# A change to a kernel

A Trainium2 kernel in raw Bass for eight cores. Each change is traced through the code before it is run; then its result is given, and at the end why.

## The inputs

From the reference program:

~~~python
D_MODEL = 2048
BATCH = 4
SEQ = 2048
DEPTH = 2
DEC_BATCH = 32
DEC_SEQ = 1
PAST_LEN = 16384
MIX_WIDTH = D_MODEL
ATTN_WIDTH = MIX_WIDTH // 2
GM_WIDTH = MIX_WIDTH - ATTN_WIDTH
HEAD_DIM = 64
N_HEADS = ATTN_WIDTH // HEAD_DIM
N_KV_HEADS = N_HEADS // 4
GQA_GROUP = N_HEADS // N_KV_HEADS
WINDOW = 128
ROPE_THETA = 10000.0
CHUNK = 128
GM_HEADS = 8
GM_HD = GM_WIDTH // GM_HEADS
D_FF = 11 * D_MODEL // 4
CONV_W = 3
KV_WIDTH = N_KV_HEADS * HEAD_DIM
IN_COLS = ATTN_WIDTH + 2 * KV_WIDTH + 2 * GM_WIDTH
EPS = 1e-6
NEG = -1e30
def setup_inputs(seed: int = 0) -> dict:
    key = jax.random.key(seed)
    ks = jax.random.split(key, 24)
    nrm = lambda k, shape, s: jax.random.normal(k, shape, dtype=jnp.float32) * s
    D = D_MODEL
    return {
        "x_prompt": nrm(ks[0], (BATCH, SEQ, D), 1.0),
        "x_sample": nrm(ks[1], (DEC_BATCH, DEC_SEQ, D), 1.0),
        "cache_k": nrm(ks[2], (DEPTH, DEC_BATCH, WINDOW, N_KV_HEADS, HEAD_DIM), 1.0),
        "cache_v": nrm(ks[3], (DEPTH, DEC_BATCH, WINDOW, N_KV_HEADS, HEAD_DIM), 1.0),
        "state_conv": nrm(ks[4], (DEPTH, DEC_BATCH, CONV_W - 1, D_FF), 1.0),
        "c_prompt": nrm(ks[5], (BATCH, D), 1.0),
        "c_sample": nrm(ks[6], (DEC_BATCH, D), 1.0),
        "w_ada": nrm(ks[7], (DEPTH, D, 6 * D), 0.3 * D ** -0.5),
        "b_ada": nrm(ks[8], (DEPTH, 6 * D), 0.02),
        "g_norm1": 1.0 + nrm(ks[9], (DEPTH, D), 0.02),
        "g_norm2": 1.0 + nrm(ks[10], (DEPTH, D), 0.02),
        "w_in": nrm(ks[11], (DEPTH, D, IN_COLS), D ** -0.5),
        "gm_gain": 1.0 + nrm(ks[12], (DEPTH, GM_WIDTH), 0.02),
        "gm_ws": nrm(ks[13], (DEPTH, GM_HEADS, CHUNK, CHUNK), CHUNK ** -0.5),
        "gm_bs": 1.0 + nrm(ks[14], (DEPTH, GM_HEADS, CHUNK), 0.02),
        "sinks": nrm(ks[15], (DEPTH, N_HEADS), 1.0),
        "w_out": nrm(ks[16], (DEPTH, MIX_WIDTH, D), MIX_WIDTH ** -0.5),
        "w_gate": nrm(ks[17], (DEPTH, D, D_FF), D ** -0.5),
        "w_up": nrm(ks[18], (DEPTH, D, D_FF), D ** -0.5),
        "conv_w": nrm(ks[19], (DEPTH, CONV_W, D_FF), CONV_W ** -0.5),
        "conv_b": nrm(ks[20], (DEPTH, D_FF), 0.02),
        "w_down": nrm(ks[21], (DEPTH, D_FF, D), D_FF ** -0.5),
        "g_final": 1.0 + nrm(ks[22], (D,), 0.02),
    }
~~~

## The kernel

This version passes the check below. Parts that the changes do not touch are left out, as marked.

~~~python
import contextlib
import numpy as np
import concourse.bass as bass
import concourse.mybir as mybir
from concourse.bass_utils import run_bass_kernel_spmd
F32 = mybir.dt.float32
BF16 = mybir.dt.bfloat16
AF = mybir.ActivationFunctionType
ALU = mybir.AluOpType
AX = mybir.AxisListType
D = 2048
NCH = 16
DFF = 5632
NFF = 44
SG = 4
C0 = 124
X0 = 252
PC = 1408
HW = PC - C0 + SG
XW = PC - X0 + SG
# ... lines 21 to 27 left out
ROW = XW * 4
LAYER = [dict(kb=1, qb=2, o0=252, n0=252, f0=254, cut=[252, 640, 1026, 1412], fcut=[254, 640, 1026, 1412]),
         dict(kb=2, qb=3, o0=382, n0=382, f0=384, cut=[382, 727, 1070, 1412], fcut=[384, 727, 1070, 1412])]
def pairs(cut):
    return list(zip(cut[:-1], cut[1:]))
TABLE = [("cT", 80), ("b", 192), ("g", 80), ("cw", 264), ("cb", 88), ("sk", 32), ("skr", 4), ("w00", 16), ("flag", 1),
         ("cos", 13 * 32), ("sin", 13 * 32), ("nsin", 13 * 32)]
TAB = {}
_o = 0
for _n, _w in TABLE:
    TAB[_n] = (_o, _w)
    _o += _w
TABW = _o
TABLE_B = [("ident", 128), ("ones", 128), ("mean", 128), ("mask", 512), ("smask", 136), ("tri", 128), ("bs", 256)]
TABB = {}
_o = 0
for _n, _w in TABLE_B:
    TABB[_n] = (_o, _w)
# ... lines 46 to 52 stand in the diff
        nq, ng = 12 - LAYER[l]["qb"], 12 - LAYER[l]["kb"]
        out += [("kv", l, 0)]
        for t in range(2 * nq + 4):
            if t in (0, nq):
# ... lines 57 to 63 stand in the diff
            if l == 0 and t in ADA_STEPS:
                out += [("ada", 0, 16 + ADA_STEPS.index(t))]
        out += [("u", l, 1), ("u", l, 2)]
        out += [("ada", 0, j) for j in (32, 33)] if l == 0 else []
        out += [("u", l, 3)]
        out += [("ada", 0, j) for j in (34, 35)] if l == 0 else []
        for j in range(4):
            out += [("oa", l, j)]
            out += [("ada", 0, 36 + j)] if l == 0 else []
        out += [("og", l, j) for j in range(4)]
        for fc in range(NFF):
            out += [("gu", l, fc)]
            if 4 <= fc < NFF - 4 and fc % 2 == 0:
                out += [("dn", l, fc // 4 - 1, (fc % 4) // 2)]
            out += [("ada", l, j) for j in ada_late(fc)]
            if l == 0:
                out += [("ada", 1, j) for j in ada_beside(fc)]
# ... lines 81 to 90 left out
SLABS = slab_list()
SLAB = {k: s for s, k in enumerate(SLABS)}
class Counts:
# ... lines 94 to 96 left out
    def sem(self, name):
        if name not in self.handle:
            self.handle[name] = self.es.enter_context(self.nc.semaphore(name))
            self.n[name] = 0
        return self.handle[name]
    def up(self, name, key=None, by=1):
        sem = self.sem(name)
        self.n[name] += by
        self.now[name, key] = self.n[name]
        return sem, by
    def at(self, name, key=None):
        sem = self.sem(name)
        return sem, (self.noted[name, key] if self.noted is not None else 1)
def slab_homes(noted):
    home, before, when = [], [], {}
    inside = [None] * (NS + 2 * FAR)
    for s, key in enumerate(SLABS):
        l, homes = int(s >= SLAB["kv", 1, 0]), range(NS)
# ... lines 115 to 120 left out
        if SLAB["gu", l, 0] <= s < SLAB["dn", l, 9, 0]:
            homes = range(NS + FAR)
        elif SLAB["kv", l, 0] <= s < SLAB["u", l, 0]:
            homes = list(range(NS)) + [NS + FAR, NS + FAR + 1]
        if noted is None:
            q = s % NS
        else:
            q = min(homes, key=lambda i: -1 if inside[i] is None else noted["order", when.get(inside[i], inside[i])])
        home.append(q)
        before.append(inside[q])
        inside[q] = s
    return home, before
def emit(nc, es, noted):
    def din(name, shape):
        return nc.dram_tensor(name, list(shape), F32, kind="ExternalInput").ap()
    def dout(name, shape):
        return nc.dram_tensor(name, list(shape), F32, kind="ExternalOutput").ap()
    w_all = din("w_all", [len(SLABS), 128, 4096])
    x0_d = din("x0", [128, NCH, X0 - C0])
    x_d = din("x", [128, NCH, XW])
# ... lines 141 to 158 left out
    x_keep = nc.dram_tensor("x_keep", [128, NCH, XW], F32, kind="Internal").ap()
    T = Counts(nc, es, noted)
    up, at = T.up, T.at
    pe, act, dve, pool, sp = nc.tensor, nc.scalar, nc.vector, nc.gpsimd, nc.sync
    def sb(name, shape, dt=F32):
        return es.enter_context(nc.sbuf_tensor(name, list(shape), dt))
    x_at = -(-nc.sbuf_base // 32) * 32
    xT = sb("xT", [128, NCH, XW])
    hT = sb("hT", [128, NCH, HW], BF16)
    ring = [sb("ring%d" % i, [128, 4096], BF16) for i in range(NS)]
# ... lines 169 to 178 left out
    def place(name, off, shape, dt=F32):
        return nc.alloc_sbuf_tensor_at(name, list(shape), dt, offset=stage0 + off)
    ring += [place("far%d" % i, 22432 + 8192 * i, [128, 4096], BF16) for i in range(FAR)]
    def place_away(name, off, shape, dt=F32):
        size = int(np.prod(shape[1:])) * (4 if dt == F32 else 2)
        assert off + size <= NCH * ROW, off + size
        return nc.alloc_sbuf_tensor_at(name, list(shape), dt, offset=x_at + off)
    ring += [place_away("away%d" % i, 8192 * i, [128, 4096], BF16) for i in range(FAR)]
    def tab(name, a=0, b=None):
        o, w = TAB[name]
        return table[:, o + a:o + (w if b is None else b)]
    def tabb(name, a=0, b=None):
        o, w = TABB[name]
        return tableb[:, o + a:o + (w if b is None else b)]
# ... lines 193 to 198 left out
    at_bank = {}
    def nxt():
        b = turn[0]
        turn[0] = (b + 1) % around[0]
        return b
    home, before = slab_homes(noted)
    nth = [1 + home[:s].count(home[s]) for s in range(len(SLABS))]
    finished = [0]
    def done(s, name, key):
        T.now["order", s] = finished[0]
        T.now["done", s] = (name, key)
        finished[0] += 1
    def pool_slab(s):
        if before[s] in [("far", 0), ("far", 1)]:
            nm = (before[s][1], 1)
# ... lines 214 to 220 stand in the diff
                pool.wait_ge(*at(part))
        elif before[s] is not None:
            pool.wait_ge(*(at(*noted["done", before[s]]) if noted is not None else at("ada_mm", 0)))
        pool.dma_start(out=ring[home[s]][:, :], in_=w_all[s]).then_inc(T.sem("slab%d_in" % home[s]), 16)
    def all_kept(engine):
        for part in ("x_kept0", "x_kept1", "x_kept2"):
            engine.wait_ge(*at(part))
        engine.wait_ge(*at("x_kept3", 3))
    def pe_slab(s):
        pe.wait_ge(T.sem("slab%d_in" % home[s]), 16 * nth[s])
    def slab(s, k):
        return ring[home[s]][:, :].rearrange("p (k n) -> p k n", k=k)
    hc = lambda g: g - C0
    xc = lambda g: g - X0
    def pe_ada(l, j):
        s = SLAB["ada", l, j]
        b = nxt()
        at_bank["ada", l, j] = b
        pe_slab(s)
        pe.wait_ge(*at(*busy[b]))
        v = slab(s, 16)
# ... lines 242 to 248 left out
    def dve_ada(l, j):
        b = at_bank["ada", l, j]
# ... lines 251 to 254 left out
                          op=ALU.add).then_inc(*up("ada_add", (l, j)))
    def dve_gain(l, pi):
        off = 16 if pi == 0 else 64
        for j in range(0, 16) if pi == 0 else range(24, 40):
            dve.wait_ge(*at("ada_add", (l, j)))
        dve.scalar_tensor_tensor(out=A5[:, 2 * l + pi, :, :], in0=modT[:, l, off:off + 16, :], scalar=1.0,
                                 in1=tab("g", (2 * pi + l) * 16, (2 * pi + l) * 16 + 16).unsqueeze(2).to_broadcast(
                                     [128, 16, 5]), op0=ALU.add, op1=ALU.mult).then_inc(*up("gain5", (l, pi)))
    NO = REGION - 24960
    sq = [place("sq%d" % i, NO + 3136 * i, [128, 4, 392], BF16) for i in range(2)]
    tn = [place("tn%d" % i, NO + 6272 + 6208 * i, [128, 4, 388]) for i in range(2)]
    rs = [place("rs%d" % i, NO + 18688 + 1568 * i, [128, 392]) for i in range(4)]
    x0 = place("x0", 0, [128, NCH, 128])
    TILES = {(0, 0): [(C0, X0)] + pairs(LAYER[0]["cut"]), (0, 1): pairs(LAYER[0]["cut"]), (1, 0): pairs(LAYER[0]["cut"]),
             (1, 1): pairs(LAYER[1]["cut"]), (2, 0): pairs(LAYER[1]["fcut"])}
# ... lines 270 to 276 stand in the diff
    def x_cols(nm, n, c4):
        a, b = TILES[nm][n]
        if a < X0:
            return x0[:, 4 * c4:4 * c4 + 4, :]
        return xT[:, 4 * c4:4 * c4 + 4, xc(a):xc(b)]
    def norm_act_square(nm, n, c4, ready):
        a, b = TILES[nm][n]
        for name, key in ready:
            act.wait_ge(*at(name, key))
        old = prior(nm, n, 2 - c4)
        if old:
            act.wait_ge(*at("nrm_mm", old))
        act.activation(out=sq[c4 % 2][:, :, 0:b - a], in_=x_cols(nm, n, c4), func=AF.Square).then_inc(
            *up("nrm_sq", (nm, n, c4)))
    def norm_pe_mean(nm, n, c4):
        a, b = TILES[nm][n]
        if c4 == 0:
            at_bank["nrm", nm, n] = 7
            pe.wait_ge(*at(*busy[7]))
        pe.wait_ge(*at("nrm_sq", (nm, n, c4)))
        for j in range(4):
            ins = pe.matmul(bank[7][:, 0:b - a], mean, sq[c4 % 2][:, j, 0:b - a], start=(c4 == 0 and j == 0),
                            stop=(c4 == 3 and j == 3))
        ins.then_inc(*up("nrm_mm", (nm, n, c4)))
        busy[7] = ("nrm_sqrt", (nm, n))
    def norm_act_root(nm, n):
        a, b = TILES[nm][n]
        act.wait_ge(*at("nrm_mm", (nm, n, 3)))
        act.activation(out=rs[n][:, 0:b - a], in_=bank[at_bank["nrm", nm, n]][:, 0:b - a], func=AF.Sqrt,
                       bias=eps[:, 0:1]).then_inc(*up("nrm_sqrt", (nm, n)))
    def norm_dve_root(nm, n):
        a, b = TILES[nm][n]
        dve.wait_ge(*at("nrm_sqrt", (nm, n)))
        dve.reciprocal(out=rs[n][:, 0:b - a], in_=rs[n][:, 0:b - a]).then_inc(*up("nrm_rs", (nm, n)))
    def norm_dve_step(nm, n, c4, h_free):
        l, pi = nm
        a, b = TILES[nm][n]
        w, last = b - a, b == PC + SG
        sh = 0 if pi == 0 else 48
        p = w - SG if last else w
        if c4 == 0:
            dve.wait_ge(*at("nrm_rs", (nm, n)))
            dve.wait_ge(*at(*h_free))
# ... lines 320 to 326 stand in the diff
                          op=ALU.mult).then_inc(*up("nrm_t", (nm, n, c4)))
        if last:
            dve.wait_ge(*at("nrm_t", (nm, n, c4)))
            ch = 4 * c4 + 3
            dve.tensor_scalar(out=hT[:, ch, hc(a):hc(a) + p], in0=t[:, 3, 0:p], scalar1=A5[:, 2 * l + pi, ch, 0:1],
                              scalar2=modT[:, l, sh + ch, 0:1], op0=ALU.mult, op1=ALU.add)
            dve.tensor_tensor(out=t[:, :, p:w], in0=t[:, :, p:w], in1=A5[:, 2 * l + pi, 4 * c4:4 * c4 + 4, 1:5],
                              op=ALU.mult).then_inc(*up("nrm_ts", (nm, c4)))
            dve.wait_ge(*at("nrm_ts", (nm, c4)))
            dve.tensor_tensor(out=hT[:, 4 * c4:4 * c4 + 4, hc(PC):hc(PC) + SG], in0=t[:, :, p:w],
                              in1=modT[:, l, sh + 4 * c4:sh + 4 * c4 + 4, 1:5], op=ALU.add).then_inc(
                *up("h_dve", (nm, n, c4)))
    def norm_dve_flag(nm):
        dve.wait_ge(*at("h_act", (nm, 0, 3)))
        dve.tensor_scalar(out=hT[:, :, hc(382):hc(384)], in0=hT[:, :, hc(382):hc(384)], scalar1=tab("flag"),
                          scalar2=None, op0=ALU.mult).then_inc(*up("h_flag", nm))
    def norm_act_step(nm, n, c4, h_free):
        l, pi = nm
        a, b = TILES[nm][n]
        last = b == PC + SG
# ... lines 347 to 353 stand in the diff
            ch = 4 * c4 + j
            ins = act.activation(out=hT[:, ch, hc(a):hc(a) + p], in_=tn[c4 % 2][:, j, 0:p], func=AF.Identity,
                                 bias=modT[:, l, sh + ch, 0:1], scale=A5[:, 2 * l + pi, ch, 0:1])
        ins.then_inc(*up("h_act", (nm, n, c4)))
    def beside_pe(nm, k):
        if k:
            norm_pe_mean(nm, (k - 1) // 4, (k - 1) % 4)
    def beside_act(nm, k, ready, step):
        n, j = divmod(k, 4)
        if k < 12:
            norm_act_square(nm, n, j, ready)
        if n and j == 0:
            norm_act_root(nm, n - 1)
        if n == 3:
            for c4 in range(4):
# ... lines 369 to 372 left out
    def beside_dve(nm, k, step):
        n, j = divmod(k, 4)
        if n == 3:
            norm_dve_root(nm, 2)
            for c4 in range(4):
                step(2, c4)
        elif n and j:
            if j == 1:
                norm_dve_root(nm, n - 1)
            for c4 in ((0,), (1, 2), (3,))[j - 1]:
                step(n - 1, c4)
        elif n == 2 and nm[1] == 1:
            norm_dve_flag(nm)
    def pe_h(nm, n):
        pe.wait_ge(*at("h_act", (nm, n, 3)))
        if nm == (0, 0) or n == len(TILES[nm]) - 1:
            pe.wait_ge(*at("h_dve", (nm, n, 3)))
        if nm[1] == 1 and n == 0:
            pe.wait_ge(*at("h_flag", nm))
    def tile_of(nm, g):
# ... lines 393 to 407 stand in the diff
            if n == 0:
                act.wait_ge(*at("x_in%d" % c4))
            if i >= 2:
                act.wait_ge(*at("nrm_mm", (nm, turns[i - 2][1], turns[i - 2][0])))
            act.activation(out=sq[i % 2][:, :, 0:b - a], in_=x_cols(nm, n, c4), func=AF.Square).then_inc(
                *up("nrm_sq", (nm, n, c4)))
        def pe_mean(i):
            c4, n = turns[i]
            a, b = TILES[nm][n]
            q = 4 + n
            pe.wait_ge(*at("nrm_sq", (nm, n, c4)))
            for j in range(4):
                ins = pe.matmul(bank[q][:, 0:b - a], mean, sq[i % 2][:, j, 0:b - a], start=(c4 == 0 and j == 0),
                                stop=(c4 == 3 and j == 3))
            ins.then_inc(*up("nrm_mm", (nm, n, c4)))
            at_bank["nrm", nm, n] = q
            busy[q] = ("nrm_sqrt", (nm, n))
        def dve_pair(k):
            ch, last = 2 * k, k == 7
            dve.wait_ge(*at("ada_add", (0, k)))
            dve.scalar_tensor_tensor(out=A5[:, 0, ch:ch + 2, :], in0=modT[:, 0, 16 + ch:18 + ch, :], scalar=1.0,
                                     in1=tab("g", ch, ch + 2).unsqueeze(2).to_broadcast([128, 2, 5]), op0=ALU.add,
                                     op1=ALU.mult).then_inc(*up("gain2", k))
            for n in range(nt):
                a, b = TILES[nm][n]
                w, end = b - a, b == PC + SG
                p = w - SG if end else w
                i = nt * k + n
# ... lines 436 to 439 left out
                src = x0[:, ch:ch + 2, :] if a < X0 else xT[:, ch:ch + 2, xc(a):xc(b)]
                if k == 0:
                    dve.wait_ge(*at("nrm_rs", (nm, n)))
                dve.tensor_tensor(out=t[:, 0:2, 0:w], in0=src, in1=rs[n][:, 0:w].unsqueeze(1).to_broadcast([128, 2, w]),
                                  op=ALU.mult).then_inc(*up("nrm_t", (nm, n, k)))
                dve.wait_ge(*at("nrm_t", (nm, n, k)))
                if n == 0:
                    dve.wait_ge(*at("gain2", k))
                ins = dve.tensor_scalar(out=hT[:, ch + 1, hc(a):hc(a) + p], in0=t[:, 1, 0:p], scalar1=A5[:, 0, ch + 1, 0:1],
                                        scalar2=modT[:, 0, ch + 1, 0:1], op0=ALU.mult, op1=ALU.add)
                if end:
# ... lines 451 to 453 left out
                    ins = dve.tensor_tensor(out=hT[:, ch:ch + 2, hc(PC):hc(PC) + SG], in0=t[:, 0:2, p:w],
                                            in1=modT[:, 0, ch:ch + 2, 1:5], op=ALU.add)
                ins.then_inc(*up("h_dve", mark(i)))
        def act_pair(k):
            ch = 2 * k
            act.wait_ge(*at("gain2", k))
            for n in range(nt):
                a, b = TILES[nm][n]
                p = b - a - SG if b == PC + SG else b - a
                i = nt * k + n
                act.wait_ge(*at("nrm_t", (nm, n, k)))
                act.activation(out=hT[:, ch, hc(a):hc(a) + p], in_=tn[i % 2][:, 0, 0:p], func=AF.Identity,
                               bias=modT[:, 0, ch, 0:1], scale=A5[:, 0, ch, 0:1]).then_inc(*up("h_act", mark(i)))
        def mark(i):
            k, n = divmod(i, nt)
            return (nm, n, 3) if k == 7 else (nm, n, ("pair", k))
        def pe_side():
# ... lines 471 to 473 left out
            for k, j in enumerate(FIRST):
                pe_ada(0, j)
                if k < 4:
                    for n in range(nt):
                        pe_mean(nt * k + n)
            around[0] = 8
        def act_side():
# ... lines 481 to 484 left out
            for i in range(4 * nt):
                act_square(i)
            for n in range(nt):
                norm_act_root(nm, n)
            for k in range(8):
                act_pair(k)
        def dve_side():
# ... lines 492 to 497 left out
            for j in FIRST[:FREE]:
                dve_ada(0, j)
            for n in range(nt):
                norm_dve_root(nm, n)
            for k in range(8):
                for j in FIRST[max(2 * k, FREE):2 * k + 2]:
                    dve_ada(0, j)
                dve_pair(k)
        def pool_side():
            pool.dma_start(out=tableb[:, :], in_=tableb_d).then_inc(*up("tableb_in", None, 16))
            for j in FIRST:
                pool_slab(SLAB["ada", 0, j])
# ... lines 510 to 512 left out
    def mixing_memory(l):
        kb0 = LAYER[l]["kb"]
        groups = list(range(kb0, 11)) + ["s"]
        NG = len(groups)
        WX = PC + SG - LAYER[l]["o0"]
# ... lines 518 to 524 left out
        M.update(KT=mem("KT1", [128, 2, (11 - kb0) * 128], BF16), ksm=mem("ksm1", [128, 2, 8], BF16),
                 V=mem("V1", [128, 11 - kb0, 128], BF16), Vsm=mem("Vsm1", [128, 128], BF16),
                 P=[mem("Pr%d" % i, [128, 4, 256], BF16) for i in range(2)],
                 PT=[mem("PT%d" % i, [128, 8, 128], BF16) for i in range(2)])
        M["rows0"] = off[0] // ROW
        M.update(ggf=mem("ggf", [128, 1024]), ggs=mem("ggs", [SG, 1024]), gain=mem("gain_t", [128, 1024]))
        M["rows1"] = off[0] // ROW
        M.update(wm=mem("wm", [128, 8, 128], BF16), junk=mem("junk", [128, 512], BF16), ssq=mem("ssq", [128, NG, 2]),
                 rstd=mem("rstd", [128, NG, 2]), wsd=mem("wsd", [SG, 8, SG], BF16),
                 Gall=mem("Gall", [128, 8, NG, 128], BF16))
# ... lines 535 to 544 left out
    def pe_gate_unit(l, h, ti):
        s = SLAB["u", l, h // 2]
        a, z = pairs(LAYER[l]["cut"])[ti]
        if h % 2 == 0 and ti == 0:
            pe_slab(s)
        v = slab(s, 16)
# ... lines 551 to 559 left out
    def act_gate_unit(l, h, ti, A):
        a, z = pairs(LAYER[l]["cut"])[ti]
# ... lines 562 to 565 left out
    def attention(l):
        nm = (l, 0)
# ... lines 568 to 571 left out
        kvs = list(range(kb0, 11)) + ["small"]
        qs = list(range(qb0, 11)) + ["small"]
        nq = len(qs)
        WX = PC + SG - o0
# ... lines 576 to 593 left out
        hsq = mem("hsq", [128, NCH, 8], BF16)
        Qz = mem("Qz", [64, 2, 160], BF16)
        Qe = mem("Qe", [64, 2, 32], BF16)
        Ps = mem("Ps", [64, 136], BF16)
        PTs = mem("PTs", [128, 64], BF16)
        PTx = mem("PTx", [8, 64], BF16)
        st = [mem("st%d" % i, [128, 7, 4]) for i in range(3)]
        qb = [mem("qb%d" % i, [128, 512], BF16) for i in range(2)]
        qT = mem("qT", [128, 4, 128], BF16)
        spare = mem("spare", [128, 2])
        kf, ks_, vf, vs_ = [mem("st_" + c, [128, 128]) for c in ("kf", "ks", "vf", "vs")]
        assert offs[0] <= ACTA, offs[0]
        actA = place("actA_%d" % l, ACTA, [128, 8, WX], BF16)
        ac = lambda g: g - o0
        steps = 2 * nq + 4
# ... lines 609 to 615 stand in the diff
            return (p, n - 1) if n else (p - 1, nq - 2) if p else None
        def rope_index(kind, b):
            if b != "small":
                return b - 1
            return 10 + l + (1 if kind == "q" else 0)
        def rows(b):
            return 8 if b == "small" else 128
        def kb_last(n):
            return max(k for k in range(len(kvs)) if k % KB == n % KB)
        def pe_kv(p, n):
            s = SLAB["kv", l, p]
            b = kvs[n]
            R = rows(b)
            q = nxt()
            at_bank["kv", p, n] = q
            if p == 0 and b != "small":
                pe_h(nm, tile_of(nm, 128 * b + 128))
            pe.wait_ge(*at(*busy[q]))
            v = slab(s, 16)
            if p == 0 and b == "small":
                pe.wait_ge(*at("h_small", l))
            cols = (lambda c: hsk[:, c, :]) if b == "small" else (lambda c: hT[:, c, hc(128 * b):hc(128 * b + 128)])
            for c in range(NCH):
                ins = pe.matmul(bank[q][0:R, 0:256], cols(c), v[:, c, :], start=(c == 0), stop=(c == NCH - 1))
            ins.then_inc(*up("kv_mm", (l, p, n)))
            done(s, "kv_mm", (l, p, n))
            busy[q] = ("v_copy", (l, p, n))
        def pe_ktr(p, n):
            b = kvs[n]
            R = rows(b)
            q = nxt()
            at_bank["ktr", p, n] = q
            pe.wait_ge(*at("k_rope", (l, p, n)))
            pe.wait_ge(*at(*busy[q]))
            for i in range(2):
                for par in range(2):
                    ins = pe.transpose(out=bankb[q][64 * par:64 * par + 64, i * 128:i * 128 + R],
                                       in_=kb[n % KB][0:R, i * 64:(i + 1) * 64], identity=ident[0:R, 0:R])
            ins.then_inc(*up("k_tr", (l, p, n)))
            busy[q] = ("k_T", (l, p, n))
        def pe_q(p, n):
# ... lines 657 to 662 left out
            for half in range(2):
                s = SLAB["q", l, p, half]
                if n == 0:
                    pe_slab(s)
                v = slab(s, 8)
# ... lines 668 to 694 left out
        def pe_scores(p, n):
            pe.wait_ge(*at("q_Ts" if qs[n] == "small" else "q_T", (l, p, n)))
            if qs[n] == "small":
                q = nxt()
                at_bank["s", p, n, 0] = q
                pe.wait_ge(*at("k_T", (l, p, len(kvs) - 1)))
                pe.wait_ge(*at("v_copy", (l, p, len(kvs) - 1)))
# ... lines 702 to 783 left out
        def pe_gv(ps, n):
# ... lines 785 to 789 left out
            g0 = hc(PC) if b == "s" else hc(128 * b)
            for half in range(2):
                s = SLAB["gv", l, ps, half]
                if n == 0:
                    pe_slab(s)
                v = slab(s, 8)
# ... lines 796 to 799 left out
                    done(s, "gv_mm", (l, ps, n))
            ins.then_inc(*up("gv_mm", (l, ps, n)))
            busy[q] = ("gv_gelu", (l, ps, n))
        def pe_side():
            around[0], turn[0] = 6, 0
            pe_slab(SLAB["kv", l, 0])
            early = 2 if l else 0
            if early:
                for t in range(6):
                    pe_kv(0, t)
                for t in range(early):
                    pe_q(0, t)
                for t in range(len(kvs)):
                    pe_ktr(0, t)
# ... lines 814 to 822 stand in the diff
                if inside(t - 2):
                    pe_qtr(*pn(t - 2))
                if early <= t and inside(t):
                    pe_q(*pn(t))
                if gv_at(t):
# ... lines 828 to 839 stand in the diff
                    pe_ptr(*pn(t - 3))
                if ada_at(t):
                    pe_ada(0, ada_at(t))
                if inside(t - 2):
                    pe_scores(*pn(t - 2))
            around[0] = 8
        def act_table(func):
            k = 0 if func == AF.Exp else 1
            act.activation(out=spare[:, k:k + 1], in_=eps[:, 0:1], func=func)
        def act_exp(p, n):
            if qs[n] == "small":
                q = at_bank["s", p, n, 0]
                s = st[2]
                act.wait_ge(*at("nm", (l, p, n, 1)))
                if p:
# ... lines 855 to 898 left out
        def act_o(p, n):
# ... lines 900 to 903 left out
            if b == "small":
# ... lines 905 to 907 left out
                act.activation(out=actA[:, 4 * p:4 * p + 4, ac(PC):ac(PC) + SG], in_=src[:, :, 4:8],
# ... lines 909 to 912 left out
        def act_kv(p, n):
            b = kvs[n]
            R = rows(b)
            q = at_bank["kv", p, n]
            act.wait_ge(*at("k_rope", (l, p, n)))
            dst = Vsm[p][0:8, :] if b == "small" else V[p][:, b - kb0, :]
            if l and p and n == 0:
                all_kept(act)
            if b in (10, "small"):
                f = vf if b == 10 else vs_
                if p:
                    act.wait_ge(*at("kv_out", (l, 0)))
                act.activation(out=f[0:R, :], in_=bank[q][0:R, 128:256], func=AF.Copy).then_inc(*up("v_f32", (l, p, n)))
            act.activation(out=dst, in_=bank[q][0:R, 128:256], func=AF.Copy).then_inc(*up("v_copy", (l, p, n)))
        def act_kT(p, n):
            b = kvs[n]
            R = rows(b)
            q = at_bank["ktr", p, n]
            act.wait_ge(*at("k_tr", (l, p, n)))
            dst = ksm[p][:, :, :] if b == "small" else KT[p][:, :, (b - kb0) * 128:(b - kb0 + 1) * 128]
            act.activation(out=dst, in_=bankb[q][:, 0:256].rearrange("p (i n) -> p i n", i=2)[:, :, 0:R],
                           func=AF.Copy).then_inc(*up("k_T", (l, p, n)))
        def act_gelu(ps, n):
            R = SG if M["groups"][n] == "s" else 128
            act.wait_ge(*at("gv_mm", (l, ps, n)))
            if l and n == ps == 0:
                all_kept(act)
            src = bank[at_bank["gv", ps, n]][0:R, :]
            if M["groups"][n] not in (10, "s"):
                src = src.rearrange("p (h c) -> p h c", h=4)
            act.activation(out=M["gelu"](ps, n), in_=src, func=AF.Gelu_apprx_tanh).then_inc(*up("gv_gelu", (l, ps, n)))
# ... lines 944 to 955 stand in the diff
                    act_qT(*pn(t - 2))
                if inside(t - 3):
                    act_exp(*pn(t - 3))
                    if gv_at(t) or u_at(t):
                        act_table(AF.Gelu_apprx_tanh)
                if gv_at(t):
# ... lines 962 to 971 stand in the diff
                    act_pT(*pn(t - 3))
        last_rope = []
        def dve_rope(key, src, dst, nh, R, ri):
            if last_rope:
                dve.wait_ge(*at(*last_rope[-1]))
            x = src.rearrange("p (h a f) -> p h a f", h=nh, a=2)
            cb = tab("cos", ri * 32, ri * 32 + 32)[0:R, :].unsqueeze(1).to_broadcast([R, 2 * nh, 32])
            sn = tab("sin", ri * 32, ri * 32 + 32)[0:R, :].unsqueeze(1).to_broadcast([R, nh, 32])
            ns = tab("nsin", ri * 32, ri * 32 + 32)[0:R, :].unsqueeze(1).to_broadcast([R, nh, 32])
            a = ta[0:R, 0:64 * nh]
            b = tb[0:R, 0:64 * nh].rearrange("p (h a f) -> p h a f", h=nh, a=2)
            dve.tensor_tensor(out=a.rearrange("p (g f) -> p g f", f=32), in0=src.rearrange("p (g f) -> p g f", f=32),
                              in1=cb, op=ALU.mult)
            dve.tensor_tensor(out=b[:, :, 0, :], in0=x[:, :, 1, :], in1=ns, op=ALU.mult)
            dve.tensor_tensor(out=b[:, :, 1, :], in0=x[:, :, 0, :], in1=sn, op=ALU.mult).then_inc(*up("rope_t", key))
            dve.wait_ge(*at("rope_t", key))
            return dve.tensor_tensor(out=dst, in0=a, in1=tb[0:R, 0:64 * nh], op=ALU.add)
        def dve_small_h():
            dve.wait_ge(*at("h_act", (nm, len(TILES[nm]) - 1, 3)))
            dve.wait_ge(*at("h_dve", (nm, len(TILES[nm]) - 1, 3)))
            for dst, g in ((hsk, 128 * kb0 - 4), (hsq, qh)):
                dve.tensor_copy(out=dst[:, :, 0:4], in_=hT[:, :, hc(g):hc(g) + 4])
                ins = dve.tensor_copy(out=dst[:, :, 4:8], in_=hT[:, :, hc(PC):hc(PC) + SG])
            ins.then_inc(*up("h_small", l))
        def dve_k(p, n):
            b = kvs[n]
            R = rows(b)
            q = at_bank["kv", p, n]
            dve.wait_ge(*at("kv_mm", (l, p, n)))
            if n >= KB:
                dve.wait_ge(*at("k_tr", (l, p, n - KB)))
            elif p:
                dve.wait_ge(*at("k_tr", (l, p - 1, kb_last(n))))
            dst = kb[n % KB][0:R, :]
            if b in (10, "small"):
                f = kf if b == 10 else ks_
                if p:
                    dve.wait_ge(*at("kv_out", (l, p - 1)))
                dve_rope((l, "k", p, n), bank[q][0:R, 0:128], f[0:R, :], 2, R, rope_index("k", b)).then_inc(
                    *up("k_f32", (l, p, n)))
                dve.wait_ge(*at("k_f32", (l, p, n)))
                dve.tensor_copy(out=dst, in_=f[0:R, :]).then_inc(*up("k_rope", (l, p, n)))
            else:
                dve_rope((l, "k", p, n), bank[q][0:R, 0:128], dst, 2, R, rope_index("k", b)).then_inc(
                    *up("k_rope", (l, p, n)))
            last_rope.append(("k_rope", (l, p, n)))
# ... lines 1018 to 1104 left out
            b = M["groups"][n]
            R = SG if b == "s" else 128
            g = M["gelu"](ps, n)
            flat = b in (10, "s")
            dve.wait_ge(*at("gv_gelu", (l, ps, n)))
            if n == ps == 0:
                dve.memset(M["ssq"][:, :, :], 0.0).then_inc(*up("gv_zero", l))
                dve.wait_ge(*at("gv_zero", l))
            else:
                dve.wait_ge(*at("gv_ssq", (l, ps, n - 1) if n else (l, ps - 1, NG - 1)))
            o = M["junk"][0:R, :] if flat else M["junk"][0:R, :].rearrange("p (h c) -> p h c", h=4)
            dve.scalar_tensor_tensor(out=o, in0=g, scalar=1.0, in1=g, op0=ALU.mult, op1=ALU.mult,
                                     accum_out=M["ssq"][0:R, n, ps:ps + 1]).then_inc(*up("gv_ssq", (l, ps, n)))
        def dve_side():
# ... lines 1119 to 1129 stand in the diff
                        dve_pnorm(*pn(t - 3), 0)
                if gv_at(t - 1):
                    dve_gv(*gv_at(t - 1))
                if inside(t - 3):
# ... lines 1134 to 1141 stand in the diff
                    dve_pT(*pn(t - 3))
                if ada_at(t):
                    dve_ada(0, ada_at(t))
            if gv_at(steps - 1):
                dve_gv(*gv_at(steps - 1))
        def pool_caches(p):
            if p:
                pool.wait_ge(*at("pv_mm", (l, p - 1, nq - 1)))
            elif l:
                pool.wait_ge(*at("down_mm", (0, 10, 15, 2)))
                pool.wait_ge(*at("keep_out", 0))
            pool.dma_start(out=cK[:, :, :].rearrange("p k n -> p (k n)"), in_=ckT_d[l, p]).then_inc(
                *up("cache_in", (l, p, 0), 16))
            pool.dma_start(out=cV[:, :, :].rearrange("p k n -> p (k n)"), in_=cv_d[l, p]).then_inc(
                *up("cache_in", (l, p), 16))
        def pool_side():
            for key in SLABS[SLAB["kv", l, 0]:SLAB["u", l, 0]]:
                pool_slab(SLAB[key])
                if key in [("gv", l, 0, 1), ("gv", l, 1, 1)]:
                    pool_caches(key[2])
        def sp_side():
# ... lines 1163 to 1166 left out
            for p in range(2):
                n10, nsm = len(kvs) - 2, len(kvs) - 1
# ... lines 1169 to 1179 left out
    def dve_into_x(l, gate, m, b, a, z, wait, mark):
        w = z - a
        p = w - SG if z == PC + SG else w
        dve.wait_ge(*at(*wait))
        ins = dve.scalar_tensor_tensor(out=xT[:, m, xc(a):xc(a) + p], in0=bank[b][:, 0:p],
                                       scalar=modT[:, l, gate + m, 0:1], in1=xT[:, m, xc(a):xc(a) + p], op0=ALU.mult,
                                       op1=ALU.add)
        if z == PC + SG:
            ins = dve.tensor_copy(out=sacc[:, m, :], in_=bank[b][:, p:w])
        ins.then_inc(*up(*mark))
    def dve_samples(l, gate, wait, key, m0=0, m1=NCH):
# ... lines 1191 to 1194 left out
        dve.tensor_tensor(out=xT[:, m0:m1, xc(PC):xc(PC) + SG], in0=xT[:, m0:m1, xc(PC):xc(PC) + SG],
                          in1=sacc[:, m0:m1, :], op=ALU.add).then_inc(*up("x_s2", key))
    def pe_out(l, kind, act_of, order, tiles, extra):
        seen = []
        o0 = LAYER[l]["o0"]
        for n, (j, ti) in enumerate(order):
            s = SLAB[kind, l, j]
# ... lines 1202 to 1205 left out
            v = slab(s, 8)
# ... lines 1207 to 1218 left out
    def gated_mlp(l, nm2, actA, nq, M):
# ... lines 1220 to 1223 left out
        WX = PC + SG - o0
        ac = lambda g: g - o0
        tiles = pairs(L["cut"])
# ... lines 1227 to 1231 left out
        banks_s = [list(range(qb0, qb0 + 4)), list(range(qb0 + 4, qb0 + 8)), list(range(qb0 + 8, 11))]
# ... lines 1233 to 1289 left out
        def act_side():
# ... lines 1291 to 1303 left out
            for k in range(13):
                ready = [("x_s2", (l, "og", k - 8))] if k >= 8 else [("out_add", (l, "og", 4 * (k % 4) + 3, k // 4))]
                beside_act(nm2, k, ready, lambda n, c4: norm_act_step(nm2, n, c4, ("u_mm", (l, 7, 2))))
        def dve_gate(h):
            for x, blocks in enumerate(banks_s):
# ... lines 1309 to 1314 left out
                if x == 2:
                    dve.tensor_tensor(out=A[h][:, 0:nh], in0=bank[q][:, 256:256 + nh], in1=A[h][:, 0:nh], op=ALU.mult)
                    ins = dve.tensor_tensor(out=A[h][:, ac(PC):ac(PC) + SG], in0=bank[q][:, 264:264 + SG],
                                            in1=A[h][:, ac(PC):ac(PC) + SG], op=ALU.mult)
                ins.then_inc(*up("sg_gate", (l, h, x)))
        def dve_side():
# ... lines 1321 to 1326 left out
            for n in [NG - 1, NG - 2] + list(range(NG - 2)):
# ... lines 1328 to 1366 left out
            for k in range(13):
# ... lines 1368 to 1373 left out
                beside_dve(nm2, k, lambda n, c4: norm_dve_step(nm2, n, c4, ("u_mm", (l, 7, 2))))
        def pool_side():
            for key in SLABS[SLAB["u", l, 0]:SLAB["gu", l, 0]]:
                pool_slab(SLAB[key])
        def sp_side():
            def come_back(k):
                m, end = back[k], back[k + 1]
                src = x_keep[:, m:end, xc(o0):XW] if l else x_d[:, m:end, :]
                sp.dma_start(out=xT[:, m:end, xc(o0):XW] if l else xT[:, m:end, :], in_=src).then_inc(
# ... lines 1383 to 1398 left out
    def channel_mlp(l, nm2, nm_next):
# ... lines 1400 to 1403 left out
        WF = PC + SG - f0
# ... lines 1405 to 1424 left out
        def pe_down(g, m, ti):
            s = SLAB["dn", l, g, m // 8]
# ... lines 1427 to 1432 left out
            v = slab(s, 4)
# ... lines 1434 to 1440 left out
        def pe_last(m, ti):
# ... lines 1442 to 1445 left out
            for g in (9, 10):
                s = SLAB["dn", l, g, m // 8]
# ... lines 1448 to 1451 left out
                v = slab(s, 4)
# ... lines 1453 to 1459 left out
        def pe_gate(fc, ti):
            a, z = tiles[ti]
            v = slab(SLAB["gu", l, fc], 32)
# ... lines 1463 to 1472 left out
        def pe_up(fc, ti):
            a, z = tiles[ti]
            v = slab(SLAB["gu", l, fc], 32)
# ... lines 1476 to 1483 left out
            done(SLAB["gu", l, fc], "up_mm", (l, fc, ti))
        def pe_side():
            for part in turns:
                fc = part[0][0]
                dn = downs(fc)
                if part[0][1] == 0:
                    pe_slab(SLAB["gu", l, fc])
# ... lines 1491 to 1512 left out
        def act_tap0(fc, ti):
# ... lines 1514 to 1519 left out
            old = c_before(fc, ti)
            if old:
                act.wait_ge(*at("glu", old))
# ... lines 1523 to 1530 left out
        def act_side():
# ... lines 1532 to 1537 left out
            for k in range(13):
                ready = [("x_s2", (l, "dn", 10, k - 8))] if k >= 8 else [("down_add", (l, 10, 4 * (k % 4) + 3, k // 4))]
                beside_act(nm_next, k, ready, final_act if nm_next[0] == 2 else
                           lambda n, c4: norm_act_step(nm_next, n, c4, ("up_mm", (l, NFF - 1, 2))))
# ... lines 1542 to 1567 left out
        def dve_side():
# ... lines 1569 to 1605 left out
            for k in range(13):
# ... lines 1607 to 1611 left out
                beside_dve(nm_next, k, final_dve if nm_next[0] == 2 else
                           lambda n, c4: norm_dve_step(nm_next, n, c4, ("up_mm", (l, NFF - 1, 2))))
        AT_ONCE = (2, 3)
        def final_dve(n, c4):
# ... lines 1616 to 1618 left out
            if n == 2 and c4 in AT_ONCE:
                for ch in range(4 * c4, 4 * c4 + 4):
                    v = xT[:, ch, xc(a):xc(z)]
# ... lines 1622 to 1625 left out
            v = xT[:, 4 * c4:4 * c4 + 4, xc(a):xc(z)]
            dve.tensor_tensor(out=v, in0=v, in1=rs[n][:, 0:z - a].unsqueeze(1).to_broadcast([128, 4, z - a]),
                              op=ALU.mult).then_inc(*up("fin_t", (n, c4)))
        def final_act(n, c4):
# ... lines 1630 to 1633 left out
            for j in range(4):
                ch = 4 * c4 + j
                v = xT[:, ch, xc(a):xc(z)]
                ins = act.activation(out=v, in_=v, func=AF.Copy, scale=tab("g", 64 + ch, 65 + ch))
            ins.then_inc(*up("fin_y", (n, c4)))
        def pool_side():
            for key in SLABS[SLAB["gu", l, 0]:SLAB["dn", l, 10, 1] + 1]:
                pool_slab(SLAB[key])
        def sp_side():
# ... lines 1643 to 1653 left out
            if l == 1:
                for n, (a, z) in enumerate(tiles):
                    for c4 in range(4):
                        sp.wait_ge(*(at("fin_z", c4) if n == 2 and c4 in AT_ONCE else at("fin_y", (n, c4))))
                        sp.dma_start(out=y_o[:, 4 * c4:4 * c4 + 4, a - f0:z - f0],
                                     in_=xT[:, 4 * c4:4 * c4 + 4, xc(a):xc(z)]).then_inc(*up("y_out", (n, c4), 16))
# ... lines 1660 to 1663 left out
            else:
                for ti, (a, z) in enumerate(tiles[:2]):
                    a = max(a, LAYER[1]["o0"])
                    sp.wait_ge(*at("down_add", (l, 10, 15, ti)))
                    sp.dma_start(out=x_keep[:, :, xc(a):xc(z)], in_=xT[:, :, xc(a):xc(z)]).then_inc(
                        *up("x_kept%d" % ti, None, 16))
                a, z = tiles[2]
                for c4 in range(4):
                    sp.wait_ge(*at("x_s2", (l, "dn", 10, c4)))
                    sp.dma_start(out=x_keep[:, 4 * c4:4 * c4 + 4, xc(a):xc(z)],
                                 in_=xT[:, 4 * c4:4 * c4 + 4, xc(a):xc(z)]).then_inc(
# ... lines 1675 to 1681 left out
    return T.now
# ... lines 1683 to 1696 left out
def _cols(a):
    return np.ascontiguousarray(a.reshape(-1, 128).T)
def _slab(key, w):
    kind, l = key[0], key[1]
    if kind == "ada":
# ... lines 1702 to 1722 left out
def kernel(**inputs):
# ... lines 1724 to 1816 left out
    res = run_bass_kernel_spmd(_NC_CACHE["nc"], in_maps, core_ids=list(range(8)))
# ... lines 1818 to 1845 left out
~~~

## The check

Each version is built for the chip and then run in the instruction-level simulator with its race detector on. The run must end, and the outputs must be finite and agree with the reference within bounds. A version can fail by a data race, a semaphore race, a deadlock, NaN or inf, wrong values, a read of memory that it has not written, or a refusal by the build. The simulator fills memory that was never written with NaN and refuses most reads of bytes that still belong to an earlier tile. The race detector takes semaphore waits and drains, with what follows from them, as order. Queue order serves between TensorE's matmuls and transposes, except in the row-tile case below; on another engine it does not order a compute instruction's write after an earlier compute instruction's read, whatever the distance. It also counts as data races, when nothing orders them, two engines on one PSUM bank and 32-partition quadrant, reads included; two matmuls from different row tiles of one tiling mode into one bank and quadrant; and two Pool instructions in which different Q7 cores both read or both write the same 16 partitions, the cores being counted from each operand's start partition. A wait on an engine's compute instruction covers its earlier compute instructions. Most reads of SBUF or PSUM bytes last written under another tensor's name are refused, padding included.

## Change 1, to the kernel above

~~~diff
--- before.py
+++ after.py
@@ -46,7 +46,7 @@
     _o += _w
 TABBW = _o
 FIRST = [j + k for j in range(8) for k in (8, 0)]
-ADA_STEPS = list(range(2, 9)) + list(range(15, 24))
+ADA_STEPS = list(range(4, 11)) + list(range(15, 24))
 def slab_list():
     out = [("ada", 0, j) for j in FIRST]
     for l in range(2):
@@ -57,7 +57,7 @@
                 out += [("q", l, t // nq, half) for half in range(2)]
             if t in (2, 2 + ng):
                 out += [("gv", l, (t - 2) // ng, half) for half in range(2)]
-            if t == 1:
+            if t == (1 if l else 4):
                 out += [("kv", l, 1)]
             if t == 2 * nq + 1:
                 out += [("u", l, 0)]
@@ -214,7 +214,7 @@
             pool.wait_ge(*at("h_act", (nm, 2, 3)))
             pool.wait_ge(*at("h_dve", (nm, 2, 3)))
         elif before[s] == ("away", 0):
-            pool.wait_ge(*at("nrm_t", ((0, 0), 3, 7)))
+            pool.wait_ge(*at("nrm_t", ((0, 0), 3, 3)))
         elif before[s] == ("away", 1):
             pool.wait_ge(*at("nrm_t", ((1, 0), 2, 0)))
             for part in ("x_kept0", "x_kept1", "x_kept2"):
@@ -270,7 +270,7 @@
     norm_seq = [(0, 0), (0, 1), (1, 0), (1, 1), (2, 0)]
     def prior(nm, n, k):
         i = norm_seq.index(nm)
-        steps = [(norm_seq[0], t, 3) for t in range(len(TILES[norm_seq[0]]))]
+        steps = [(norm_seq[0], t, 3) for t in range(3)] + [(norm_seq[0], 3, c) for c in range(4)]
         steps += [(m, t, c) for m in norm_seq[1:i + 1] for t in range(len(TILES[m])) for c in range(4)]
         j = steps.index((nm, n, 0)) - k
         return steps[j] if j >= 0 else None
@@ -320,7 +320,7 @@
         old = prior(nm, n, 2 - c4)
         if old:
             dve.wait_ge(*at("h_act", old))
-            if TILES[old[0]][old[1]][1] == PC + SG:
+            if old[0] == (0, 0) or TILES[old[0]][old[1]][1] == PC + SG:
                 dve.wait_ge(*at("h_dve", old))
         t = tn[c4 % 2]
         dve.tensor_tensor(out=t[:, :, 0:w], in0=x_cols(nm, n, c4), in1=rs[n][:, 0:w].unsqueeze(1).to_broadcast([128, 4, w]),
@@ -347,7 +347,7 @@
         p = b - a - SG if last else b - a
         sh = 0 if pi == 0 else 48
         if c4 == 0:
-            act.wait_ge(*at("gain5", (l, pi)))
+            act.wait_ge(*(at("gain2", 7) if nm == (0, 0) else at("gain5", (l, pi))))
             act.wait_ge(*at(*h_free))
         act.wait_ge(*at("nrm_t", (nm, n, c4)))
         for j in range(3 if last else 4):
@@ -393,15 +393,21 @@
         return [n for n, (a, b) in enumerate(TILES[nm]) if a < g <= b][0]
     def prologue():
         nm = (0, 0)
-        nt = len(TILES[nm])
+        nt = len(TILES[nm]) - 1
         FREE = 6
+        cut = xc(TILES[nm][nt][0])
         turns = [(c4, n) for c4 in range(4) for n in range(nt)]
         def sp_side():
             sp.dma_start(out=table[:, :], in_=table_d).then_inc(*up("table_in", None, 16))
             sp.dma_start(out=x0[:, :, :], in_=x0_d).then_inc(*up("x0_in", None, 16))
             for c4 in range(4):
-                sp.dma_start(out=xT[:, 4 * c4:4 * c4 + 4, :], in_=x_d[:, 4 * c4:4 * c4 + 4, :]).then_inc(
+                sp.dma_start(out=xT[:, 4 * c4:4 * c4 + 4, 0:cut], in_=x_d[:, 4 * c4:4 * c4 + 4, 0:cut]).then_inc(
                     *up("x_in%d" % c4, None, 16))
+            s = SLAB["ada", 0, FIRST[-1]]
+            sp.wait_ge(T.sem("slab%d_in" % home[s]), 16 * nth[s])
+            for c4 in range(4):
+                sp.dma_start(out=xT[:, 4 * c4:4 * c4 + 4, cut:XW], in_=x_d[:, 4 * c4:4 * c4 + 4, cut:XW]).then_inc(
+                    *up("x_end_in%d" % c4, None, 16))
         def act_square(i):
             c4, n = turns[i]
             a, b = TILES[nm][n]
@@ -609,7 +615,9 @@
         pn = lambda g: divmod(g, nq)
         inside = lambda g: 0 <= g < 2 * nq
         gv_at = lambda t: divmod(t - 2, NG) if 0 <= t - 2 < 2 * NG else None
-        kv_at = lambda t: t - 1 if 0 <= t - 1 < len(kvs) else None
+        ahead = len(kvs) if l else 7
+        later = [(0, n) for n in range(ahead, len(kvs))] + [(1, n) for n in range(len(kvs))]
+        kv_at = lambda t: later[t - 2 + l] if 0 <= t - 2 + l < len(later) else None
         u_at = lambda t: [divmod(2 * (t - 2 * nq - 1) + k, 3) for k in range(2)] if t > 2 * nq else []
         ada_at = lambda t: 16 + ADA_STEPS.index(t) if l == 0 and t in ADA_STEPS else None
         def before(p, n):
@@ -814,9 +822,11 @@
                     if t in (1, 3, 5, 6):
                         pe_kv(0, {1: 6, 3: 7, 5: 8, 6: 9}[t])
             else:
-                for t in range(len(kvs) + 1):
-                    if t < len(kvs):
+                for t in range(ahead + 1):
+                    if t < ahead:
                         pe_kv(0, t)
+                    if 1 <= t < 5:
+                        norm_pe_mean(nm, 3, t - 1)
                     if t >= 1:
                         pe_ktr(0, t - 1)
             for t in range(steps):
@@ -828,12 +838,12 @@
                     pe_gv(*gv_at(t))
                 if inside(t - 4):
                     pe_values(*pn(t - 4))
-                if kv_at(t) is not None:
-                    if t == 1:
+                if kv_at(t):
+                    if kv_at(t) == (1, 0):
                         pe_slab(SLAB["kv", l, 1])
-                    pe_kv(1, kv_at(t))
-                if kv_at(t - 1) is not None:
-                    pe_ktr(1, kv_at(t - 1))
+                    pe_kv(*kv_at(t))
+                if kv_at(t - 1):
+                    pe_ktr(*kv_at(t - 1))
                 for unit in u_at(t):
                     pe_gate_unit(l, *unit)
                 if inside(t - 3):
@@ -944,12 +954,19 @@
         def act_side():
             if l:
                 act.wait_ge(*at("keep_out", 0))
-            for t in range(len(kvs) + 1):
-                if t < len(kvs):
+            for t in range(ahead + 1):
+                if t < ahead:
                     act_kv(0, t)
+                if l == 0 and 1 <= t < 5:
+                    norm_act_square(nm, 3, t - 1, [("x_end_in%d" % (t - 1), None)])
+                if l == 0 and t == 5:
+                    norm_act_root(nm, 3)
                 if t >= 1:
                     act_kT(0, t - 1)
             for t in range(steps):
+                if l == 0 and t < 2:
+                    for c4 in ((0, 1), (2, 3))[t]:
+                        norm_act_step(nm, 3, c4, ("gain2", 7))
                 if inside(t - 3):
                     act_table(AF.Exp)
                 if inside(t - 2):
@@ -962,10 +979,10 @@
                     act_gelu(*gv_at(t))
                 if inside(t - 4):
                     act_o(*pn(t - 4))
-                if kv_at(t) is not None:
-                    act_kv(1, kv_at(t))
-                if kv_at(t - 1) is not None:
-                    act_kT(1, kv_at(t - 1))
+                if kv_at(t):
+                    act_kv(*kv_at(t))
+                if kv_at(t - 1):
+                    act_kT(*kv_at(t - 1))
                 for unit in u_at(t):
                     act_gate_unit(l, *unit, M["A"])
                 if inside(t - 3):
@@ -1119,11 +1136,18 @@
             if l:
                 dve.wait_ge(*at("keep_out", 0))
             dve.memset(Qz[:, :, :], 0.0).then_inc(*up("Qz_zero", l))
-            for t in range(len(kvs)):
-                if t == len(kvs) - (4 if l else 1):
+            for t in range(ahead):
+                if l and t == len(kvs) - 4:
                     dve_small_h()
                 dve_k(0, t)
+                if l == 0 and t == 5:
+                    norm_dve_root(nm, 3)
             for t in range(steps):
+                if l == 0 and t < 2:
+                    for c4 in ((0, 1), (2, 3))[t]:
+                        norm_dve_step(nm, 3, c4, ("gain2", 7))
+                if l == 0 and t == 2:
+                    dve_small_h()
                 if inside(t - 3):
                     dve_max(*pn(t - 3))
                     if qs[pn(t - 3)[1]] != "small":
@@ -1134,8 +1158,8 @@
                     dve_pnorm(*pn(t - 3), 1)
                 if inside(t - 1):
                     dve_q(*pn(t - 1))
-                if kv_at(t) is not None:
-                    dve_k(1, kv_at(t))
+                if kv_at(t):
+                    dve_k(*kv_at(t))
                 if inside(t - 2) and pn(t - 2)[1] == nq - 1:
                     dve_small_q(pn(t - 2)[0])
                 if inside(t - 3):
~~~

### Trace

1. The hunks in order.
- `ADA_STEPS` becomes 4..10 and 15..23, still 16 entries.
- The slab ("kv",0,1) moves in the load order from t=1 to t=4.
- The "away" 0 wait becomes `nrm_t ((0,0),3,3)`.
- `prior` lists tile 3 of norm (0,0) with four steps.
- `norm_dve_step` also waits on `h_dve` for that norm.
- `norm_act_step` waits on `gain2` 7 there.
- The prologue handles three tiles, and xT is loaded as columns 0:cut and then cut:XW, on `x_end_in0..3`.
- Layer 0 attention does seven kv blocks ahead. The other four move to t=2..5, and pair 1 starts at t=6.
- PE, ACT and DVE take norm tile 3 into attention (bank 7, sq, tn, rs[3]). `dve_small_h` moves to t=2.

2. Indices. In layer 0 `kvs` is 1..10 plus small, 11 entries. nq=10 and steps=24. `later` has 4+11=15 entries, and `kv_at(t)=later[t-2]`: t=2 gives (0,7), t=5 gives (0,10), t=6 gives (1,0), t=16 gives (1,10). In layer 1 `ahead` is 10, so `later[t-1]` gives (1,0) at t=1, as before. Tuples are truthy and None is not. The indices hold.

3. Do the ahead blocks read unwritten hT? Tiles are (124,252), (252,640), (640,1026), (1026,1412). The last ahead block is b=7, columns 896..1024, in tile 2. Block 8 ends at 1152 and is issued at t=2, where `pe_h` waits `h_act` and `h_dve` of (3,3). ACT and DVE issue those at t=1. Small needs `h_small`, signalled by DVE at t=2, and is used at t=5. This closes.

4. sq reuse. The prologue runs i=0..11, and i=10 (tile 1, c4=3) uses sq[0] while i=11 uses sq[1]. For tile 3, c4=0, `prior` with k=2 gives steps[1]=(nm,1,3), which is i=10. c4=1 gives i=11, and c4=2 and 3 give (3,0) and (3,1). Closed by the `nrm_mm` wait.

5. tn reuse. The pairs run i=0..23, and mark(22)=(nm,1,3), mark(23)=(nm,2,3). `norm_dve_step` picks exactly those for tn[0] and tn[1], and waits on both `h_act` and the added `h_dve`. For norm (0,1), c4=0 gives (0,0),3,2, which exists on both counters because tile 3 is last. Closed.

6. Data of tile 3. ACT waits `x_end_in0..3` before its squares. DVE follows through `nrm_sqrt` and `nrm_rs`. A5 is ordered by `h_free` = ("gain2",7), on DVE as well, where the Trainium skill (VectorE) says that queue order does not make a read after a write safe. Bank 7 is outside the rotation of six, and `norm_pe_mean` waits `busy[7]`. The SP wait on `slab%d_in` at 16*nth is the same threshold that PE uses. Closed.

7. Can tile 3 deadlock in the ahead loop? PE mean c at t=c+1 needs ACT's square at the same t, behind `act_kv(0,t)`, whose kv matmul PE has already issued. The root on ACT at t=5 follows mean 3. DVE's root follows `dve_k(0,5)`. No cycle is printed.

8. The stage region. Qz is memset before the tile 3 squares write sq at REGION-24960. Do they overlap? The starting offsets, ACTA and REGION are in left-out lines, so this remains open.

9. Slab order against slab lifetime. The pool loads in list order: kv0, q00, q01, gv00, gv01, kv1 (t==4, appended before the ada of that t), ada16, ada17. `homes` in this stretch is NS ring slots plus two away slots, NS+2 in all.
- PE at t=4 issues q(0,4), gv(0,2), kv(0,9) and then `pe_ada(0, 16)`, which waits for ada16's slab.
- At that point kv0 is live until `pe_kv(0,10)` at t=5. q00 and q01 are live until t=9, gv00 and gv01 until t=12, and kv1 is loaded ahead and first used at t=6.
- That is six live slabs, and ada16 needs a seventh slot.
- In the old code kv0 was finished before t=0, so q00, q01, kv1, gv00, gv01 and one ada slab made six.

10. What happens with six slots? `q = min(homes, ...)` would choose for ada16 the slab that finishes first, kv0. Pool then waits `at(*noted["done", before[s]])`, which is `kv_mm` (0,0,10), issued by PE at t=5. PE is held in t=4 by `pe_slab` of ada16. PE waits for Pool's load and Pool waits for PE: a cycle, on every schedule. With seven slots it does not arise.

11. How large is NS? Its line is left out, so only a partial sum is possible. The Trainium skill (SBUF) gives about 208 KiB usable, 212992 bytes.
- xT takes 16*1160*4=74240 and hT 16*1288*2=41216.
- The tables take 2005*4=8020 and 1416*2=2832, and modT, A5 and sacc about 5.4 KB.
- By that figure some 81 KB remain for the ring and the stage.
- The stage must hold attention memory up to ACTA plus actA, 8*1160*2=18560. The printed attention tensors from hsq on take about 7 KB. K, V, the caches, rope scratch and kb plausibly bring ACTA near 22 KB, so the stage is near 41 KB.
- That leaves about 40 KB, and five 8192-byte slots need 40960. Four slots look likelier than five, though the margin is within hidden lines.

12. Could kv0 itself land in an away slot, which now needs tile 3's `nrm_t` and hence kv matmuls? That would also be a cycle. The choice depends on the hidden `when` map. An away slot tied to the prologue's end would rank after the earlier ada slabs, so kv0 probably avoids it.

13. Weighing. The norm hand-over closes in every printed line. The exposed place is the slab ring: kv0's life now reaches t=5 while kv1 is loaded before ada16, so seven slots are needed where six served. With NS=4 PE and Pool stop for good at t=4 of layer 0. The Qz overlap is second and undecided. The forecast is a deadlock, with real doubt because NS is unseen.

Verdict before the run: it deadlocks (chance of passing: 45 in 100).

### Result

The version passed the check.

## Why change 1 passed

A near version failed with a data race:

~~~text
RaceCondition: Single-core race (core 0)
WRITE(away0_45) without proper synchronization with prior op WRITE(xT) that updates x_end_in0 to 16, but this WRITE only waited on x_end_in0 >= 0. Both are SDMA packets (numbered per (queue, engine) ring, over the whole run, in the order their producers registered them): prior is packets on HWDGE queue of SP (qSPDynamicHW) engines 0,1,2,3,4,5,6,7,8,9,10,11,12,13,14,15 (#6 on engine 0); current is packets on SWDGE queue 0 (qPoolDynamic) engines 0,1,2,3,4,5,6,7,8,9,10,11,12,13,14,15 (#24 on engine 0): different DMA queues, and nothing but a waited semaphore orders packets across queues. Remedy:  [cut]
[cut]
~~~

From that version to this one:

~~~diff
--- before.py
+++ after.py
@@ -215,5 +215,5 @@
             pool.wait_ge(*at("h_dve", (nm, 2, 3)))
         elif before[s] == ("away", 0):
-            pool.wait_ge(*at("nrm_t", ((0, 0), 2, 7)))
+            pool.wait_ge(*at("nrm_t", ((0, 0), 3, 3)))
         elif before[s] == ("away", 1):
             pool.wait_ge(*at("nrm_t", ((1, 0), 2, 0)))
@@ -1141,5 +1141,5 @@
                     dve_small_h()
                 dve_k(0, t)
-                if l == 0 and t == 4:
+                if l == 0 and t == 5:
                     norm_dve_root(nm, 3)
             for t in range(steps):
~~~

The easiest place to break is the overlay of `away0` on `xT`: `place_away("away%d" % i, 8192 * i, ...)` puts 8192 bytes over chunk 0 (4640 bytes) and part of chunk 1. The change splits the load, so SP now writes columns `cut:XW` of those chunks late, on `x_end_in0`.

The slab load into `away0` waits for `nrm_t` ((0,0),3,3). That tile-3 product follows `nrm_rs`, `nrm_sqrt`, `nrm_mm` and `nrm_sq`, whose first square waits `x_end_in0`. It also follows DVE's reads of chunks 0 to 3 at c4=0. Both the late write and those reads are ordered.

The near version waited for `nrm_t` ((0,0),2,7), a prologue product with no path from `x_end_in0`; the message says exactly that, `x_end_in0 >= 0`. The rule is the check's and the skill's: DMAs on different queues are ordered only by a waited semaphore. In the kernel before, one load and ((0,0),3,7) gave the order.

The second differing hunk closes another fault, not run by itself. With `norm_dve_root(nm, 3)` at t=4, DVE waits for ACT's root, which stands behind `act_kv(0,5)`, which waits `k_rope` from `dve_k(0,5)`, queued behind DVE's root: a cycle.

On a chip. No chip run of this version is shown, and a pass in the simulator leaves that open.

The trace in hindsight. The forecast was wrong. Steps 11 and 13 went wrong together. Steps 9 and 10 hold: seven slots are needed by `ada16`, and six would give the cycle. But step 11 turned "plausibly bring ACTA near 22 KB" into "Four slots look likelier than five". That sum missed five slots by roughly 1 KB out of an estimate, so it carried no weight. Step 13 then took that guess for NS; its "where six served" shows only that the old order needed six, not that there were only six. The pass means the seven slots exist or the cycle is otherwise absent.

Step 1 lists the new wait for `away` 0, yet no step asked which late writes it must cover; step 12 names the wait on tile 3 but asks only whether it could form a cycle. `place_away` at `x_at + off` beside the new `x_end_in%d` loads would have shown the risk and its closure. Step 7 did close the root cycle correctly. Step 8's Qz overlap was only a question; no race over it was reported in the passing run.

To carry over. When a load into a buffer is split and its last part moved later, check that every overlay of that buffer waits on something that follows the last part. A deadlock forecast should not rest on a space sum whose margin is smaller than its guessed terms.
